# A change to a kernel

A Trainium2 kernel in raw Bass. Each change is traced through the code before it is run; then its result is given, and at the end why.

## The inputs

From the reference program:

~~~python
D_MODEL = 1024
BATCH = 1
SEQ = 512
DEPTH = 2
GRID_W = 64
CTX_LEN = 256
HEAD_DIM = 64
A_HEADS = 8
A_KV_HEADS = 2
B_HEADS = 8
WIN_R = 8
WIN_C = 16
C_HEADS = 4
C_DK = 128
C_DV = 128
CONV_K = 5
CHUNK = 64
Q_BLOCK = 128
D_FF = 4 * D_MODEL
N_BRANCH = 3
ROPE_BASE = 10000.0
EPS = 1e-6
A_Q = A_HEADS * HEAD_DIM
A_KV = A_KV_HEADS * HEAD_DIM
B_W = B_HEADS * HEAD_DIM
C_K = C_HEADS * C_DK
C_V = C_HEADS * C_DV
BRANCH_W = A_Q
IN_SPLITS = (A_Q, A_KV, A_KV, B_W, B_W, B_W, 2 * C_K + C_V, C_V, 2 * C_HEADS, 2 * C_HEADS, N_BRANCH * D_MODEL)
IN_OFFSETS = [int(o) for o in np.cumsum(IN_SPLITS)[:-1]]
N_IN = sum(IN_SPLITS)
F32 = jnp.float32
kernel_name = 'hybrid_dit_gqa_natten_gdelta'
_drawn_inputs = setup_inputs
def setup_inputs(seed: int = 0) -> dict:
    key = jax.random.key(seed)
    ks = jax.random.split(key, 24)
    def nrm(k, shape, scale):
        return scale * jax.random.normal(k, shape, F32)
    def gain(k, shape):
        return 1.0 + 0.02 * jax.random.normal(k, shape, F32)
    dt = jnp.exp(jax.random.uniform(ks[10], (DEPTH, 2, C_HEADS), F32, math.log(1e-3), math.log(1e-1)))
    return {
        'x': nrm(ks[0], (BATCH, SEQ, D_MODEL), 1.0),
        'c': nrm(ks[1], (BATCH, D_MODEL), 1.0),
        'ctx': nrm(ks[2], (BATCH, CTX_LEN, D_MODEL), 1.0),
        'c_ctx': nrm(ks[3], (D_MODEL,), 1.0),
        'w_mod': nrm(ks[4], (DEPTH, D_MODEL, 6 * D_MODEL), 0.5 * D_MODEL ** -0.5),
        'b_mod': nrm(ks[5], (DEPTH, 6 * D_MODEL), 0.01),
        'norm_mix': gain(ks[6], (DEPTH, D_MODEL)),
        'w_in': nrm(ks[7], (DEPTH, D_MODEL, N_IN), D_MODEL ** -0.5),
        'q_norm_a': gain(ks[8], (DEPTH, HEAD_DIM)),
        'k_norm_a': gain(ks[9], (DEPTH, HEAD_DIM)),
        'rpb_b': nrm(ks[11], (DEPTH, B_HEADS, 2 * WIN_R - 1, 2 * WIN_C - 1), 0.1),
        'conv_c': nrm(ks[12], (DEPTH, CONV_K, 2 * C_K + C_V), CONV_K ** -0.5),
        'a_log_c': jnp.log(jax.random.uniform(ks[13], (DEPTH, 2, C_HEADS), F32, 1.0, 16.0)),
        'dt_bias_c': dt + jnp.log(-jnp.expm1(-dt)),
        'o_norm_c': gain(ks[14], (DEPTH, C_DV)),
        'w_branch': nrm(ks[15], (DEPTH, N_BRANCH, BRANCH_W, D_MODEL), BRANCH_W ** -0.5),
        'w_out': nrm(ks[16], (DEPTH, D_MODEL, D_MODEL), D_MODEL ** -0.5),
        'norm_ffn': gain(ks[17], (DEPTH, D_MODEL)),
        'w_ffn1': nrm(ks[18], (DEPTH, D_MODEL, D_FF), D_MODEL ** -0.5),
        'w_ffn2': nrm(ks[19], (DEPTH, D_FF, D_MODEL), D_FF ** -0.5),
        'norm_final': gain(ks[20], (D_MODEL,)),
    }
def setup_inputs(seed=0):
    import zlib
    import numpy as np
    out = dict(_drawn_inputs(seed))
    spreads = {}
    factors = {'b_mod': 2.698,
     'norm_mix': 8.0,
     'q_norm_a': 8.0,
     'k_norm_a': 8.0,
     'rpb_b': 23.861,
     'o_norm_c': 8.0,
     'norm_ffn': 4.414,
     'norm_final': 8.768}
    for name, (base, spread) in spreads.items():
        noise = np.random.default_rng([zlib.crc32(name.encode()), seed]).standard_normal(out[name].shape)
        drawn = base * np.exp(spread * noise) if base else spread * noise
        out[name] = jnp.asarray(drawn.astype(out[name].dtype))
    for name, factor in factors.items():
        out[name] = (out[name] * factor).astype(out[name].dtype)
    return out
~~~

## The kernel

This version passes the check below. Parts that the changes do not touch are left out, as marked.

~~~python
from contextlib import ExitStack
import numpy as np
import concourse.bass as bass
from concourse import mybir
F32 = mybir.dt.float32
F32R = mybir.dt.float32r
ALU = mybir.AluOpType
ACT = mybir.ActivationFunctionType
AX = mybir.AxisListType
P = 128
D = 1024
KC = D // P
LAT, CTX = 512, 256
TOK = LAT + CTX
TT, LT = TOK // P, LAT // P
DEPTH = 2
GRID_W, ROWS = 64, LAT // 64
HD = 64
A_H, A_KV, B_H, C_H = 8, 2, 8, 4
WIN_R, WIN_C = 8, 16
CONV = 5
FF = 4 * D
EPS = 1e-6
NEG = -1e30
SCALE = HD ** -0.5
O_QA, O_KA, O_VA, O_QB, O_KB, O_VB, O_QKV, O_Z, O_BETA, O_A, O_GATE = (
    int(v) for v in np.cumsum([0, 512, 128, 128, 512, 512, 512, 1536, 512, 8, 8]))
SLOT = KC * P
NRAW, NSPL = 3, 3
# ... lines 30 to 36 stand in the diff
    i = np.arange(P)
    same = (i[:, None] // 64) == (i[None, :] // 64)
    c[:, C_ID:C_ID + P] = np.eye(P)
# ... lines 40 to 49 left out
    freq = (10000.0 ** (-np.arange(0, HD // 2, 2, dtype=np.float32) / np.float32(HD // 2))).astype(np.float32)
    pair = (i % HD) // 2
    pos = np.where((pair < 16)[:, None], (t // GRID_W)[None, :], (t % GRID_W)[None, :]).astype(np.float32)
# ... lines 53 to 63 stand in the diff
        self.sem = ctx.enter_context(nc.semaphore(name))
        self.n, self.book, self.name = 0, book, name
    def mark(self, *key, by=1):
        self.n += by
        self.book[(self.name,) + key] = self.n
        return self.sem, by
    def at(self, *key):
# ... lines 71 to 77 stand in the diff
            return ctx.enter_context(nc.sbuf_tensor(name, shape, F32))
        def sig(name):
            return Signal(nc, ctx, name, book)
# ... lines 81 to 83 left out
        cst = sb("cst", [P, C_N])
        pcols = sb("pcols", [P, 2, P])
        ccol = sb("ccol", [P, KC, 32])
# ... lines 87 to 93 stand in the diff
        R = sb("R", [P, RN])
        fh, fl = (nc.alloc_sbuf_tensor_at(n, [P, 2, GF, TOK], F32R, offset=r_at + 4 * o)
                  for n, o in (("fh", 0), ("fl", 2 * GF * TOK)))
        PS = [ctx.enter_context(nc.psum_tensor(f"ps{i}", [P, 1024], F32)) for i in range(4)]
        def r(at, *shape):
            n = int(np.prod(shape))
            v = R[:, at:at + n]
            if len(shape) == 2:
                v = v.rearrange("p (a b) -> p a b", a=shape[0])
            if len(shape) == 3:
                v = v.rearrange("p (a b c) -> p a b c", a=shape[0], b=shape[1])
            return v
        ident, ones, blk, rot = (cst[:, c:c + P] for c in (C_ID, C_ONE, C_BLK, C_ROT))
        oC, oA, oB = r(0, 4, TOK), r(3072, 4, TOK), r(6144, 4, TOK)
        S0 = 9216
# ... lines 109 to 115 left out
        U0 = 15360
# ... lines 117 to 132 left out
        abc = sb("abc", [P, 2, 8])
        qk = r(S0, 6, TOK)
        va = r(S0 + 4608, TT, 128)
# ... lines 136 to 151 stand in the diff
        NG = FF // P // GF
# ... lines 153 to 165 left out
        ps_full = [ctx.enter_context(nc.semaphore(f"ps_full{i}")) for i in range(4)]
        ps_free = [ctx.enter_context(nc.semaphore(f"ps_free{i}")) for i in range(4)]
        w_full = [ctx.enter_context(nc.semaphore(f"w_full{i}")) for i in range(NRAW)]
        params_in, cond_in, consts_in = sig("params_in"), sig("cond_in"), sig("consts_in")
# ... lines 170 to 176 stand in the diff
            n = turn["n"]
            turn["n"] += 1
            book[("ps",) + key] = n
            if n >= 4:
                pe.wait_ge(ps_free[n % 4], 2 * (n // 4))
            return PS[n % 4]
        def full(*key):
            n = book.get(("ps",) + key, 0) if book["final"] else 0
            return ps_full[n % 4], n // 4 + 1
        def filled(*key):
            return ps_full[book[("ps",) + key] % 4], 1
        def pair(*key):
            return PS[book.get(("ps",) + key, 0) % 4]
        def free(*key, by=2):
            return ps_free[book.get(("ps",) + key, 0) % 4], by
        def read(*key):
            n = book.get(("ps",) + key, 0) if book["final"] else 0
            return ps_free[n % 4], 2 * (n // 4 + 1)
# ... lines 195 to 202 stand in the diff
        c_order = [4, 5, 6, 7, 8, 9, 10, 11, 0, 1, 2, 3]
        def mod_slot(l, i):
            cb, kk = divmod(i, 4)
            src = a["w_mod"][l, :, 512 * cb:512 * cb + 512].rearrange("(p k) n -> p k n", k=KC)
# ... lines 207 to 245 left out
        where, counts = {}, [0] * NRAW
        order = []
# ... lines 248 to 267 left out
        def _(pe):
            turn["n"] = 0
            mm, tr = nc.tensor.matmul, nc.tensor.transpose
# ... lines 271 to 293 left out
            def modulation_columns(l, cb):
                pe.wait_ge(*read("mod", l, cb))
                ps = take(pe, "modT", l, cb)
                tr(ps[:, 0:P], mrow[:, :], ident).then_inc(*filled("modT", l, cb))
            def b_project(l, x):
                name, m = ("qb", "kb", "vb")[x // 4], x % 4
                key = (name if x < 8 else "vbT", l, m)
                project(key, weights(pe, l, name, m), TOK if l == 0 or x >= 4 else LAT)
# ... lines 302 to 348 stand in the diff
                    pe.wait_ge(*act_done.at("sq", l, which, k))
                    for t0, t1 in ((0, LAT), (LAT, TOK))[:1 if ntok == LAT else 2]:
                        last = mm(ps[:, t0:t1], ones, sq_n[:, k % 2, t0:t1], start=(k == 0), stop=(k == KC - 1))
                    if k < KC - 1:
                        last.then_inc(*pe_done.mark("ss", l, which, k))
                last.then_inc(*filled("ss", l, which))
            pe.wait_ge(*consts_in.at())
            for l in range(DEPTH):
# ... lines 357 to 415 left out
                for s in range(TT):
# ... lines 417 to 468 left out
                    for c in range(2):
# ... lines 470 to 483 left out
                        for d in range(2):
                            t, cc, n = tiles[d][s], (c if d == 0 else 1 - c), 2 * s + c
                            lo, hi = 64 * cc, 64 * cc + 64
                            S = state[:, n % 2, :, :]
# ... lines 488 to 519 left out
                for j in range(6):
# ... lines 521 to 525 left out
                    last.then_inc(*filled("ass", l, j))
                    b_project(l, 2 * j)
                    pe.wait_ge(*dve_done.at("qkn", l, j))
                    ps = take(pe, "rot", l, j)
# ... lines 530 to 537 stand in the diff
                    slot_read(l, "gate", x, "gate", l, x)
# ... lines 539 to 544 left out
                    last.then_inc(*filled("br", l, x))
# ... lines 546 to 568 left out
            tr(ps[:, 0:KC], prow[0:KC, :], ident[0:KC, 0:KC]).then_inc(*filled("params", DEPTH))
            norm(DEPTH, "fin", LAT)
            pe.wait_ge(*act_done.at("fin", KC - 1))
            for t in range(LT):
                ps = take(pe, "fin", t)
                for k in range(KC):
                    last = tr(ps[:, k * P:k * P + P], fin_T[:, k, t * P:t * P + P], ident)
# ... lines 576 to 607 stand in the diff
            for t in range(TT):
                src = a["x"][0, t * P:t * P + P, :] if t < LT else a["ctx"][0, (t - LT) * P:(t - LT) * P + P, :]
                sp.dma_start(r(S0 + 1024 * t, 1024), src).then_inc(*x_in[t].mark(by=16))
            for n, (l, name, i, kn, pieces, _) in enumerate(slots):
                if n >= NRAW:
                    before = slots[n - NRAW][:3]
                    if slots[n - NRAW][5]:
                        sp.wait_ge(*pool_done.at("wlo", *before))
# ... lines 616 to 628 left out
        def _(act):
# ... lines 630 to 668 left out
            for l in range(DEPTH):
# ... lines 670 to 728 left out
                for s in range(TT):
# ... lines 730 to 750 left out
                    for c in range(2):
                        for d in range(2):
                            n, lo = 2 * s + c, 64 * (c if d == 0 else 1 - c)
# ... lines 754 to 770 left out
                A(vraw[:, 0, :], pair("vaT", l)[:, 0:TOK], ACT.Copy).then_inc(*free("vaT", l))
                act.wait_ge(*full("va", l))
                A(flat(va), pair("va", l)[:, 0:TOK], ACT.Copy).then_inc(*free("va", l))
                act.wait_ge(*read("va", l))
                for j in range(6):
                    n = TOK if j >= 4 else nt
                    if j:
# ... lines 778 to 784 stand in the diff
                        n = TOK if x >= 4 else nt
# ... lines 786 to 799 stand in the diff
                    if x >= 2:
                        act.wait_ge(*dve_done.at("merge", l, x - 2))
                    A(gsig[:, x % 2, 0:nt], pair("gate", l, x)[:, 0:nt], ACT.Sigmoid).then_inc(*free("gate", l, x))
                for k in range(KC):
                    act.wait_ge(*dve_done.at("merge", l, 23))
                    A(hh[:, k, 0:nt], mT[:, k, 0:nt], ACT.Copy).then_inc(*act_done.mark("mhi", l, k))
# ... lines 806 to 829 left out
        def _(dve):
            V = nc.vector
            def norm(l, which, ntok):
# ... lines 833 to 838 left out
                for k in range(KC + 1):
# ... lines 840 to 847 left out
                    if k:
                        dve.wait_ge(*act_done.at("hhi", l, which, k - 1))
# ... lines 850 to 885 stand in the diff
                    dve.wait_ge(*full("modT", *((l, cb - 1) if cb else (0, 11))))
# ... lines 887 to 899 left out
            def norm_gain(l, w):
                dve.wait_ge(*read("modT", l, 6 * w + 3))
# ... lines 902 to 908 stand in the diff
# ... lines 909 to 921 left out
                W = TOK + 4
# ... lines 923 to 946 left out
                for p in range(15):
                    if p < 12:
# ... lines 949 to 952 left out
                        for q in range(CONV):
                            tap = pcol[:, R_CONV + 12 * q + j:R_CONV + 12 * q + j + 1]
                            if q == 0:
                                ins = V.tensor_scalar(cacc[:, j % 2, 0:W], craw[:, j % 2, 0:W], tap, None, ALU.mult)
                            else:
                                dve.wait_ge(*dve_done.at("tap", l, j, q - 1))
                                ins = V.scalar_tensor_tensor(out=cacc[:, j % 2, 0:W], in0=craw[:, j % 2, q:q + W],
# ... lines 960 to 985 left out
# ... lines 986 to 992 stand in the diff
# ... lines 993 to 1012 left out
                        V.tensor_tensor(pbuf[d], pbuf[d], p2buf[d], ALU.mult).then_inc(*dve_done.mark("A", l, s, d))
# ... lines 1014 to 1027 left out
                            V.tensor_tensor(flat(xbuf[d]), pair("X", l, s, d, i)[:, 0:512], flat(xbuf[d]), ALU.add)\
# ... lines 1029 to 1055 left out
                to = TT if l == 0 else LT
# ... lines 1057 to 1072 left out
                for j in range(6):
# ... lines 1074 to 1083 left out
                    dve.wait_ge(*pool_done.at("cos", l, j))
                    dve.wait_ge(*read("rot", l, j))
                    V.tensor_tensor(qk[:, j, 0:LAT], rtmp[:, 0, :], rtmp[:, 1, :], ALU.add)\
                        .then_inc(*dve_done.mark("rope", l, j))
                    for m in {4: (0,), 5: (1, 2, 3)}.get(j, ()):
                        dve.wait_ge(*full("vb", l, m))
# ... lines 1090 to 1097 stand in the diff
                    dve.wait_ge(*read("gate", l, x))
                    g, acc = gsig[:, x % 2, 0:nt], mT[:, dc, 0:nt]
                    V.tensor_tensor(g if n else acc, pair("br", l, x)[:, 0:nt], g, ALU.mult).then_inc(*free("br", l, x))
                    dve.wait_ge(*read("br", l, x))
                    if n:
                        V.tensor_tensor(acc, acc, g, ALU.add).then_inc(*dve_done.mark("merge", l, x))
# ... lines 1104 to 1138 left out
        def _(pool):
            G = nc.gpsimd
# ... lines 1141 to 1165 left out
            def split(l, name, i=0):
# ... lines 1167 to 1169 left out
                G.tensor_tensor(slot_view(wl, n % NSPL, l, name, i), w,
                                slot_view(wh, n % NSPL, l, name, i).bitcast(F32), ALU.subtract)\
                    .then_inc(*pool_done.mark("wlo", l, name, i))
            def normed(l, which, ntok):
                pool.wait_ge(*dve_done.at("rs", l, which))
                for k in range(KC):
                    if k >= 3:
                        pool.wait_ge(*(act_done.at("fin", k - 3) if which == "fin" else dve_done.at("h", l, which, k - 3)))
                    G.tensor_tensor(ht[:, k % 3, 0:ntok], xT[:, k, 0:ntok], rs_n[:, 0:ntok], ALU.mult)\
                        .then_inc(*pool_done.mark("hx", l, which, k))
            for l in range(DEPTH):
                load_params(l)
            for l in range(DEPTH):
                nt = TOK if l == 0 else LAT
                if l:
                    pool.wait_ge(*dve_done.at("g", l - 1))
                for u, name in enumerate(("a_log_c", "dt_bias_c")):
                    pool.dma_start(abc[:, u, :], a[name][l].rearrange("(a d) h -> a (d h)", a=1).to_broadcast([P, 8]))\
                        .then_inc(*abc_in.mark(l, by=16))
# ... lines 1189 to 1193 left out
                pool.wait_ge(*pool_done.at("hx", l, "mix", KC - 1))
                pool.dma_start(x_store, R[:, XT0:RN]).then_inc(*spilled.mark(l, by=16))
                split(l, "ba")
# ... lines 1197 to 1215 stand in the diff
# ... lines 1216 to 1255 left out
                to = TT if l == 0 else LT
# ... lines 1257 to 1269 left out
                for j in range(6):
                    pool.wait_ge(*dve_done.at("qkn", l, j))
                    if j:
                        pool.wait_ge(*dve_done.at("rope", l, j - 1))
                    G.tensor_tensor(rtmp[:, 1, :], qk[:, j, 0:LAT], cst[:, C_COS:C_COS + LAT], ALU.mult)\
                        .then_inc(*pool_done.mark("cos", l, j))
                    for x in (2 * j + 2, 2 * j + 3):
                        if x < 12:
# ... lines 1278 to 1302 stand in the diff
                for i in range(8):
# ... lines 1304 to 1315 left out
_INS = ["x", "c", "ctx", "c_ctx", "w_mod", "b_mod", "norm_mix", "w_in", "q_norm_a", "k_norm_a", "rpb_b", "conv_c",
        "a_log_c", "dt_bias_c", "o_norm_c", "w_branch", "w_out", "norm_ffn", "w_ffn1", "w_ffn2", "norm_final"]
# ... lines 1318 to 1327 stand in the diff
    arrays = {k: np.ascontiguousarray(inputs[k]) for k in _INS}
    arrays["consts"] = constants()
    book = {"final": False}
# ... lines 1331 to 1336 left out
~~~

## The check

Each version is built for the chip and then run in the instruction-level simulator with its race detector on. The run must end, and the outputs must be finite and agree with the reference within bounds. A version can fail by a data race, a semaphore race, a deadlock, NaN or inf, wrong values, a read of memory that it has not written, or a refusal by the build. The simulator fills memory that was never written with NaN and refuses most reads of bytes that still belong to an earlier tile. The race detector takes semaphore waits and drains, with what follows from them, as order. Queue order serves between TensorE's matmuls and transposes, except in the row-tile case below; on another engine it does not order a compute instruction's write after an earlier compute instruction's read, whatever the distance. It also counts as data races, when nothing orders them, two engines on one PSUM bank and 32-partition quadrant, reads included; two matmuls from different row tiles of one tiling mode into one bank and quadrant; and two Pool instructions in which different Q7 cores both read or both write the same 16 partitions, the cores being counted from each operand's start partition. A wait on an engine's compute instruction covers its earlier compute instructions. Most reads of SBUF or PSUM bytes last written under another tensor's name are refused, padding included.

## Change 1, to the kernel above

~~~diff
--- before.py
+++ after.py
@@ -30,7 +30,7 @@
 GF = 4
 C_ID, C_ONE, C_BLK, C_ROT, C_UI, C_LI, C_US, C_LS, C_COS, C_SIN, C_MASK = (
     int(v) for v in np.cumsum([0, P, P, P, P, P, P, P, P, LAT, LAT]))
-C_N = C_MASK + GRID_W
+C_N = C_MASK + 3 * 32
 R_BMOD, R_MIX, R_FFN, R_CONV, R_ONORM, R_QN, R_KN, R_FIN = 0, 48, 56, 64, 124, 125, 126, 127
 def constants():
     c = np.zeros((P, C_N), np.float32)
@@ -53,11 +53,13 @@
     ang = pos * freq[pair % 16][:, None]
     c[:, C_COS:C_COS + LAT] = np.cos(ang)
     c[:, C_SIN:C_SIN + LAT] = np.sin(ang)
-    col = i % GRID_W
-    c0 = np.clip(col - WIN_C // 2, 0, GRID_W - WIN_C)
-    kc = np.arange(GRID_W)
-    inside = (kc[None, :] >= c0[:, None]) & (kc[None, :] < c0[:, None] + WIN_C)
-    c[:, C_MASK:C_MASK + GRID_W] = np.where(inside, 0.0, NEG)
+    half = i // 64
+    for pat, (q0, k0) in enumerate(((2, 1), (0, 0), (6, 4))):
+        col = 8 * (q0 + half) + i % 8
+        c0 = np.clip(col - WIN_C // 2, 0, GRID_W - WIN_C)
+        kcol = np.repeat(8 * (k0 + np.arange(4)), 8) + np.tile(np.arange(8), 4)
+        inside = (kcol[None, :] >= c0[:, None]) & (kcol[None, :] < c0[:, None] + WIN_C)
+        c[:, C_MASK + 32 * pat:C_MASK + 32 * pat + 32] = np.where(inside, 0.0, NEG)
     return c
 class Signal:
     def __init__(self, nc, ctx, name, book):
@@ -71,7 +73,7 @@
         if self.book["final"]:
             return self.sem, self.book[(self.name,) + key]
         return self.sem, 1
-def program(nc, a, out, scratch, toeplitz, x_store, book):
+def program(nc, a, out, x_store, book):
     book["final"] = book.get("final", False)
     with ExitStack() as ctx:
         def sb(name, shape):
@@ -87,7 +89,7 @@
         modcs = sb("modcs", [P, 2, 48, 2])
         gains = sb("gains", [P, 2, 2, KC, 2])
         small = sb("small", [P, 64])
-        eps = sb("eps", [P, 1])
+        eps = sb("eps", [P, 2])
         XT0, RN = 21504, 27648
         r_at = nc.sbuf_base if not callable(nc.sbuf_base) else nc.sbuf_base()
         r_at = (r_at + 31) // 32 * 32
@@ -136,16 +138,18 @@
         asq, arr = r(6144, TOK), r(6144 + TOK, TOK)
         rtmp = r(6144 + 2 * TOK, 2, LAT)
         qB, kB, vB = r(S0 + 5376, 4, TOK), r(S0 + 8448, 4, TOK), r(S0 + 11520, TT, 512)
-        prob = r(S0 + 14592, 2, TOK)
-        probT = r(S0 + 16128, 3, TT, P)
-        ebias = r(S0, 2, 14, GRID_W)
-        stat = sb("stat", [P, 2, 4])
+        vS = r(S0 + 14592, 3, 512)
+        vraw = r(S0 + 16128, 2, TOK)
+        prob = {"A": [r(6144 + 2 * TOK * b, 2, TOK) for b in range(2)],
+                "B": [r(S0 + at, 2, 512) for at in (3584, 17152)]}
+        probT = {"A": r(S0 + 16128, 2, TT, P), "B": r(S0 + 16128, 2, 4, P)}
+        ebias = r(S0, 4, 3, 256)
+        eraw = r(S0 + 3072, 2, 8, 32)
+        stat = sb("stat", [P, 4, 4])
         mT = r(S0, KC, TOK)
         gsig = r(S0 + 6144, 2, TOK)
-        vraw = prob
         prow = sb("prow", [P, P])
         craw_c = sb("craw_c", [P, 2, KC])
-        bpad = R[0:B_H * 15, U0 + 10240:U0 + 10240 + 127]
         mrow = sb("mrow", [P, P])
         tiles = ([4, 5, 0, 1, 2, 3], [5, 4, 3, 2, 1, 0])
         masks = {k: cst[:, c:c + P] for k, c in (("UI", C_UI), ("LI", C_LI), ("US", C_US), ("LS", C_LS))}
@@ -170,7 +174,8 @@
         spilled, x_back = sig("spilled"), sig("x_back")
         x_in = [sig(f"x_in{t}") for t in range(TT)]
         act_done, dve_done, pool_done, pe_done = sig("act_done"), sig("dve_done"), sig("pool_done"), sig("pe_done")
-        abc_in, rpb_in, pad_out, skew_out, out_done, e_in = (sig(n) for n in ("abc_in", "rpb_in", "pad_out", "skew_out", "out_done", "e_in"))
+        abc_in, out_done = sig("abc_in"), sig("out_done")
+        e_in = [sig(f"e_in{u}") for u in range(2)]
         block = ctx.enter_context(nc.Block())
         turn = {"n": 0, "w": 0}
         def take(pe, *key):
@@ -195,8 +200,14 @@
         def read_first(*key):
             sem, n = read(*key)
             return sem, n - 1
-        def att_items(l):
-            return [(h, t) for h in range(A_H) for t in range(TT if l == 0 else LT)]
+        def att_pairs(l):
+            return [(br, hp, t) for br in "AB" for hp in range(A_H // 2) for t in range(TT if l == 0 else LT)]
+        def key_tiles(br, t):
+            return 2 if t >= LT else (TT if br == "A" else 4)
+        def score_ps(l, p):
+            return (PS[0], PS[1]) if att_pairs(l)[p][0] == "A" else (PS[p % 2][:, 0:512], PS[p % 2][:, 512:1024])
+        def by_window(v):
+            return v.rearrange("p (r g c) -> p g r c", r=8, g=8)
         w_in = a["w_in"]
         def cols(w, l, c0, n=P, r0=0, rn=KC):
             return w[l, r0 * P:(r0 + rn) * P, c0:c0 + n].rearrange("(k p) n -> p k n", p=P)
@@ -302,47 +313,82 @@
                 slot_read(l, name, m, *key)
                 if x >= 9:
                     turn_values(("vb", l, m - 1), vraw[:, (m - 1) % 2, :], read("vbT", l, m - 1), vB)
+                    turn_shifted(l, m - 1)
             def turn_values(key, src, i, into):
                 pe.wait_ge(*i)
                 ps = take(pe, *key)
                 for t in range(TT):
                     last = tr(ps[:, t * P:t * P + P], src[:, t * P:t * P + P], ident)
                 last.then_inc(*filled(*key))
-            def attention(l, br):
-                q, k, v = (qk, qk, va) if br == "A" else (qB, kB, vB)
-                work = att_items(l)
-                for i in range(len(work) + 4):
-                    if i < len(work):
-                        h, t = work[i]
-                        if i == 0:
-                            pe.wait_ge(*(dve_done.at("rope", l, 5) if br == "A" else read("kb", l, 3)))
-                            pe.wait_ge(*(read("va", l) if br == "A" else read("vb", l, 3)))
-                        lo = HD * (h % 2)
-                        kc = 4 + h // 4 if br == "A" else h // 2
-                        qs = q[lo:lo + HD, h // 2, t * P:t * P + P]
-                        ps = take(pe, "S", br, l, i)
-                        if t < LT:
-                            mm(ps[:, 0:LAT], qs, k[lo:lo + HD, kc, 0:LAT], start=True, stop=True)
-                            last = mm(ps[:, LAT:TOK], qs, k[lo:lo + HD, kc, LAT:TOK], start=True, stop=True)
+            def turn_shifted(l, m):
+                ps = take(pe, "vbs", l, m)
+                for i in range(3):
+                    last = tr(ps[:, i * P:i * P + P], vraw[:, m % 2, 64 + i * P:64 + i * P + P], ident)
+                last.then_inc(*filled("vbs", l, m))
+            def attention(l):
+                work = att_pairs(l)
+                for i in range(4):
+                    pe.wait_ge(ps_free[i], 2 * ((turn["n"] - i + 3) // 4))
+                for p in range(len(work) + 2):
+                    if p < len(work):
+                        br, hp, t = work[p]
+                        if p == 0:
+                            pe.wait_ge(*dve_done.at("rope", l, 5))
+                            pe.wait_ge(*read("va", l))
+                        if (br, hp, t) == ("B", 0, 0):
+                            pe.wait_ge(*read("kb", l, 3))
+                            pe.wait_ge(*read("vb", l, 3))
+                            pe.wait_ge(*read("vbs", l, 3))
+                        back = 1 if br == "A" or work[p - 1][0] == "A" else 2
+                        if p:
+                            pe.wait_ge(*act_done.at("exp", l, p - back, 1))
+                        ps = score_ps(l, p)
+                        ctx = (LAT, TOK)
+                        if t >= LT:
+                            runs = ((0, ctx),)
+                        elif br == "A":
+                            runs = ((0, (0, LAT)), (LAT, ctx))
                         else:
-                            last = mm(ps[:, 0:CTX], qs, k[lo:lo + HD, kc, LAT:TOK], start=True, stop=True)
-                        last.then_inc(*filled("S", br, l, i))
-                    if i >= 2:
-                        ps = take(pe, "T", br, l, i - 2)
-                        if i >= 4:
-                            h, t = work[i - 4]
-                            b0 = 0 if t < LT else LT
-                            c0 = HD * (h // 4 if br == "A" else h)
-                            pe.wait_ge(*read("T", br, l, i - 4))
-                            for b in range(b0, TT):
-                                last = mm(ps[0:HD, TOK:TOK + P], v[:, b, c0:c0 + HD], probT[:, (i - 4) % 3, b - b0, :],
-                                          start=(b == b0), stop=(b == TT - 1))
-                        if i - 2 < len(work):
-                            nk = TT if work[i - 2][1] < LT else TT - LT
-                            pe.wait_ge(*dve_done.at("prob", br, l, i - 2))
+                            w0 = (0, 64, 192, 256)[t]
+                            runs = ((0, (w0, w0 + 256)), (256, ctx))
+                        for c0, (n0, n1) in runs:
+                            for u in range(2):
+                                lo = HD * u
+                                q, k = (qk[:, hp, :], qk[:, 4 + hp // 2, :]) if br == "A" else (qB[:, hp, :], kB[:, hp, :])
+                                last = mm(ps[u][:, c0:c0 + n1 - n0], q[lo:lo + HD, t * P:t * P + P], k[lo:lo + HD, n0:n1],
+                                          start=True, stop=True)
+                        last.then_inc(*pe_done.mark("S", l, p))
+                    if p >= 2:
+                        br, hp, t = work[p - 2]
+                        nk = key_tiles(br, t)
+                        pe.wait_ge(*act_done.at("probT", l, p - 2))
+                        pe.wait_ge(*dve_done.at("probT", l, p - 2))
+                        if p >= 3:
+                            pe.wait_ge(*act_done.at("o", l, p - 3))
+                        if br == "A":
+                            vt = [va[:, b, :] for b in range(TT - nk, TT)]
+                        else:
+                            vt = [vB[:, 4, :], vB[:, 5, :]]
+                            if t < LT:
+                                vt = [(vB[:, 0, :], vB[:, 1, :]), (vS[:, 0, :], vS[:, 1, :]),
+                                      (vS[:, 1, :], vS[:, 2, :]), (vB[:, 2, :], vB[:, 3, :])][t] + tuple(vt)
+                        for b in range(nk):
+                            for u in range(2):
+                                c0 = HD * (hp // 2 if br == "A" else 2 * hp + u)
+                                last = mm(PS[3][HD * u:HD * u + HD, 512:512 + P], vt[b][:, c0:c0 + HD],
+                                          probT[br][:, u, b, :], start=(b == 0), stop=(b == nk - 1))
+                        last.then_inc(*pe_done.mark("O", l, p - 2))
+                    if 1 <= p <= len(work):
+                        br, hp, t = work[p - 1]
+                        nk = key_tiles(br, t)
+                        for u in range(2):
+                            pe.wait_ge(*pool_done.at("prob", l, p - 1, u))
                             for b in range(nk):
-                                last = tr(ps[:, b * P:b * P + P], prob[:, i % 2, b * P:b * P + P], ident)
-                        last.then_inc(*filled("T", br, l, i - 2))
+                                to = PS[2][:, 512 * u + P * b:512 * u + P * b + P] if b < 4 else \
+                                    PS[3][:, 256 * u + P * (b - 4):256 * u + P * (b - 4) + P]
+                                last = tr(to, prob[br][(p - 1) % 2][:, u, b * P:b * P + P], ident)
+                            last.then_inc(*pe_done.mark("T", l, p - 1, u))
+                pe.wait_ge(*act_done.at("o", l, len(work) - 1))
             def norm(l, which, ntok):
                 ps = take(pe, "ss", l, which)
                 for k in range(KC):
@@ -530,8 +576,8 @@
                     mm(ps[:, 0:LAT], rot, qk[:, j, 0:LAT], start=True, stop=True).then_inc(*filled("rot", l, j))
                     b_project(l, 2 * j + 1)
                 turn_values(("vb", l, 3), vraw[:, 1, :], read("vbT", l, 3), vB)
-                attention(l, "A")
-                attention(l, "B")
+                turn_shifted(l, 3)
+                attention(l)
                 nt = TOK if l == 0 else LAT
                 for x in range(24):
                     project(("gate", l, x), weights(pe, l, "gate", x), nt)
@@ -576,32 +622,46 @@
                 last.then_inc(*filled("fin", t))
         def spans(n):
             return ((0, LAT, 0), (LAT, TOK, 1))[:1 if n == LAT else 2]
-        def attention(eng, l, br):
-            work = att_items(l)
-            o = oA if br == "A" else oB
-            for i in range(len(work) + 4):
-                if i < len(work):
-                    n = TOK if work[i][1] < LT else CTX
-                    eng.wait_ge(*dve_done.at("nm", br, l, i))
-                    if i >= 2:
-                        eng.wait_ge(*full("T", br, l, i - 2))
-                    nc.scalar.activation(prob[:, i % 2, 0:n], pair("S", br, l, i)[:, 0:n], ACT.Exp, scale=SCALE,
-                                         bias=stat[:, i % 2, 1:2], accum_out=stat[:, i % 2, 2:3])\
-                        .then_inc(*free("S", br, l, i))
-                if i >= 2:
-                    j = i - 2
-                    eng.wait_ge(*full("T", br, l, j))
-                    if i >= 4:
-                        h, t = work[i - 4]
-                        lo = HD * (h % 2)
-                        nc.scalar.activation(o[lo:lo + HD, h // 2, t * P:t * P + P],
-                                             pair("T", br, l, j)[0:HD, TOK:TOK + P], ACT.Copy)\
-                            .then_inc(*free("T", br, l, j, by=1 if j < len(work) else 2))
-                    if j < len(work):
-                        nb = TT if work[j][1] < LT else TT - LT
-                        nc.scalar.activation(probT[:, j % 3, 0:nb, :],
-                                             pair("T", br, l, j)[:, 0:nb * P].rearrange("p (b n) -> p b n", b=nb),
-                                             ACT.Copy).then_inc(*free("T", br, l, j, by=1 if i >= 4 else 2))
+        def attention_scalar(eng, l):
+            work = att_pairs(l)
+            for p in range(len(work) + 2):
+                if p < len(work):
+                    br, hp, t = work[p]
+                    n = key_tiles(br, t) * P
+                    for u in range(2):
+                        eng.wait_ge(*dve_done.at("max", l, p, u))
+                        if p >= 2:
+                            eng.wait_ge(*pe_done.at("T", l, p - 2, u))
+                        if p == len(work) // 2 + 1:
+                            eng.wait_ge(*pe_done.at("O", l, p - 2))
+                        sl = 2 * (p % 2) + u
+                        nc.scalar.activation(prob[br][p % 2][:, u, 0:n], score_ps(l, p)[u][:, 0:n], ACT.Exp,
+                                             bias=stat[:, sl, 0:1], accum_out=stat[:, sl, 2:3])\
+                            .then_inc(*act_done.mark("exp", l, p, u))
+                if p >= 2:
+                    br, hp, t = work[p - 2]
+                    eng.wait_ge(*pe_done.at("O", l, p - 2))
+                    if br == "A" or t >= LT:
+                        o = (oA if br == "A" else oB)[:, hp, t * P:t * P + P]
+                        ps = PS[3][:, 512:512 + P]
+                    else:
+                        o = by_window(oB[:, hp, 0:LAT])[:, 2 * t:2 * t + 2, :, :]
+                        ps = PS[3][:, 512:512 + P].rearrange("p (g r c) -> p g r c", g=2, r=8)
+                    nc.scalar.activation(o, ps, ACT.Copy).then_inc(*act_done.mark("o", l, p - 2))
+                if 1 <= p <= len(work):
+                    br, hp, t = work[p - 1]
+                    nk = key_tiles(br, t)
+                    eng.wait_ge(*pe_done.at("T", l, p - 1, 0))
+                    if p >= 2:
+                        eng.wait_ge(*pe_done.at("O", l, p - 2))
+                    nb = min(nk, 4)
+                    ins = nc.scalar.activation(probT[br][:, 0, 0:nb, :],
+                                               PS[2][:, 0:nb * P].rearrange("p (b n) -> p b n", b=nb), ACT.Copy)
+                    if nk > 4:
+                        eng.wait_ge(*pe_done.at("T", l, p - 1, 1))
+                        ins = nc.scalar.activation(probT[br][:, :, 4:6, :],
+                                                   PS[3][:, 0:512].rearrange("p (u b n) -> p u b n", u=2, b=2), ACT.Copy)
+                    ins.then_inc(*act_done.mark("probT", l, p - 1))
         @block.sync
         def _(sp):
             sp.dma_start(cst[:, :], a["consts"]).then_inc(*consts_in.mark(by=16))
@@ -778,7 +838,8 @@
                         act.wait_ge(*dve_done.at("qkn", l, j - 1))
                     A(asq[:, 0:n], qk[:, j, 0:n], ACT.Square).then_inc(*act_done.mark("asq", l, j))
                     act.wait_ge(*full("ass", l, j))
-                    A(arr[:, 0:n], pair("ass", l, j)[:, 0:n], ACT.Sqrt, scale=1.0 / HD, bias=eps[:, 0:1])\
+                    A(arr[:, 0:n], pair("ass", l, j)[:, 0:n], ACT.Sqrt, scale=1.0 if j < 4 else 1.0 / HD,
+                      bias=eps[:, 1:2] if j < 4 else eps[:, 0:1])\
                         .then_inc(*free("ass", l, j))
                     for x in (2 * j, 2 * j + 1):
                         name, m = ("qb", "kb", "vb")[x // 4], x % 4
@@ -786,14 +847,23 @@
                         high(l, name, m)
                         if x < 8:
                             act.wait_ge(*full(name, l, m))
-                            A((qB, kB)[x // 4][:, m, 0:n], pair(name, l, m)[:, 0:n], ACT.Copy).then_inc(*free(name, l, m))
+                            dst, sc = (qB, kB)[x // 4][:, m, :], (SCALE, 1.0)[x // 4]
+                            A(by_window(dst[:, 0:LAT]).rearrange("p g r c -> p r g c"),
+                              pair(name, l, m)[:, 0:LAT].rearrange("p (r g c) -> p r g c", r=8, g=8), ACT.Copy, scale=sc)\
+                                .then_inc(*free(name, l, m, by=2 if n == LAT else 1))
+                            if n == TOK:
+                                A(dst[:, LAT:TOK], pair(name, l, m)[:, LAT:TOK], ACT.Copy, scale=sc)\
+                                    .then_inc(*free(name, l, m, by=1))
                         else:
                             act.wait_ge(*full("vbT", l, m))
                             if m >= 2:
-                                act.wait_ge(*full("vb", l, m - 2))
-                            A(vraw[:, m % 2, :], pair("vbT", l, m)[:, 0:TOK], ACT.Copy).then_inc(*free("vbT", l, m))
-                attention(act, l, "A")
-                attention(act, l, "B")
+                                act.wait_ge(*full("vbs", l, m - 2))
+                            A(by_window(vraw[:, m % 2, 0:LAT]).rearrange("p g r c -> p r g c"),
+                              pair("vbT", l, m)[:, 0:LAT].rearrange("p (r g c) -> p r g c", r=8, g=8), ACT.Copy)\
+                                .then_inc(*free("vbT", l, m, by=1))
+                            A(vraw[:, m % 2, LAT:TOK], pair("vbT", l, m)[:, LAT:TOK], ACT.Copy)\
+                                .then_inc(*free("vbT", l, m, by=1))
+                attention_scalar(act, l)
                 for x in range(24):
                     high(l, "gate", x)
                     act.wait_ge(*full("gate", l, x))
@@ -850,36 +920,39 @@
                         V.tensor_tensor(hl[:, k - 1, 0:ntok], ht[:, (k - 1) % 3, 0:ntok],
                                         hh[:, k - 1, 0:ntok].bitcast(F32), ALU.subtract)\
                             .then_inc(*dve_done.mark("h", l, which, k - 1))
-            def attention(l, br):
-                work = att_items(l)
-                o = oA if br == "A" else oB
-                for i in range(len(work) + 1):
-                    if i < len(work):
-                        h, t = work[i]
-                        n = TOK if t < LT else CTX
-                        dve.wait_ge(*full("S", br, l, i))
-                        ps = pair("S", br, l, i)
-                        if br == "B" and t < LT:
-                            dve.wait_ge(*pool_done.at("E", l, h))
-                            V.tensor_tensor(ps[:, 0:LAT], ps[:, 0:LAT],
-                                            ebias[:, h % 2, 6 - 2 * t + 0:14 - 2 * t, :].rearrange("p a b -> p (a b)"),
-                                            ALU.add).then_inc(*dve_done.mark("bias", l, i))
-                            dve.wait_ge(*dve_done.at("bias", l, i))
-                        if i >= 2:
-                            dve.wait_ge(*read("S", br, l, i - 2))
-                        V.tensor_reduce(stat[:, i % 2, 0:1], ps[:, 0:n], AX.X, ALU.max, negate=True)\
-                            .then_inc(*dve_done.mark("max", br, l, i))
-                        dve.wait_ge(*dve_done.at("max", br, l, i))
-                        V.tensor_scalar(stat[:, i % 2, 1:2], stat[:, i % 2, 0:1], SCALE, None, ALU.mult)\
-                            .then_inc(*dve_done.mark("nm", br, l, i))
-                    if 1 <= i <= len(work):
-                        j = i - 1
-                        n = TOK if work[j][1] < LT else CTX
-                        dve.wait_ge(*read("S", br, l, j))
-                        V.reciprocal(stat[:, j % 2, 3:4], stat[:, j % 2, 2:3]).then_inc(*dve_done.mark("rsum", br, l, j))
-                        dve.wait_ge(*dve_done.at("rsum", br, l, j))
-                        V.tensor_scalar(prob[:, j % 2, 0:n], prob[:, j % 2, 0:n], stat[:, j % 2, 3:4], None, ALU.mult)\
-                            .then_inc(*dve_done.mark("prob", br, l, j))
+            def attention(l):
+                work = att_pairs(l)
+                for p in range(len(work) + 1):
+                    if p < len(work):
+                        br, hp, t = work[p]
+                        n = key_tiles(br, t) * P
+                        dve.wait_ge(*pe_done.at("S", l, p))
+                        for u in range(2):
+                            ps, sl = score_ps(l, p)[u], 2 * (p % 2) + u
+                            if br == "B" and t < LT:
+                                h = 2 * hp + u
+                                dve.wait_ge(*pool_done.at("E", l, h))
+                                V.tensor_tensor(ps[:, 0:256], ps[:, 0:256], ebias[:, h % 4, (1, 0, 0, 2)[t], :], ALU.add)\
+                                    .then_inc(*dve_done.mark("bias", l, p, u))
+                                dve.wait_ge(*dve_done.at("bias", l, p, u))
+                            if p >= 2:
+                                dve.wait_ge(*act_done.at("exp", l, p - 2, u))
+                            V.tensor_reduce(stat[:, sl, 0:1], ps[:, 0:n], AX.X, ALU.max, negate=True)\
+                                .then_inc(*dve_done.mark("max", l, p, u))
+                        for u in range(2):
+                            sl = 2 * (p % 2) + u
+                            dve.wait_ge(*act_done.at("exp", l, p, u))
+                            if p >= 2:
+                                dve.wait_ge(*pool_done.at("prob", l, p - 2, u))
+                            V.reciprocal(stat[:, sl, 3:4], stat[:, sl, 2:3]).then_inc(*dve_done.mark("rsum", l, p, u))
+                    if p >= 1:
+                        br, hp, t = work[p - 1]
+                        nb = min(key_tiles(br, t), 4)
+                        dve.wait_ge(*pe_done.at("T", l, p - 1, 1))
+                        if p >= 2:
+                            dve.wait_ge(*pe_done.at("O", l, p - 2))
+                        V.tensor_copy(probT[br][:, 1, 0:nb, :], PS[2][:, 512:512 + nb * P].rearrange("p (b n) -> p b n", b=nb))\
+                            .then_inc(*dve_done.mark("probT", l, p - 1))
             def modulation(l, cb):
                 dve.wait_ge(*full("mod", l, cb))
                 if (l, cb) != (0, 0):
@@ -902,7 +975,8 @@
                 V.scalar_tensor_tensor(out=gains[:, l, w, :, :], in0=modcs[:, l, 24 * w + 8:24 * w + 16, :], scalar=1.0,
                                        in1=along(pcols[:, l, R_MIX + 8 * w:R_MIX + 8 * w + 8], 2),
                                        op0=ALU.add, op1=ALU.mult).then_inc(*dve_done.mark("gain", l, w))
-            V.memset(eps[:, :], EPS).then_inc(*dve_done.mark("eps"))
+            V.memset(eps[:, 0:1], EPS)
+            V.memset(eps[:, 1:2], HD * EPS).then_inc(*dve_done.mark("eps"))
             V.memset(ccol[:, :, :], 0.0).then_inc(*dve_done.mark("ccol0"))
             for l in range(DEPTH):
                 nt = TOK if l == 0 else LAT
@@ -986,7 +1060,6 @@
                 dve.wait_ge(*act_done.at("gex0", l))
                 V.tensor_tensor(gex[:, :, 0, :], gex[:, :, 0, :], bg[:, :, 0:8], ALU.mult)\
                     .then_inc(*dve_done.mark("gb", l))
-                dve.wait_ge(*pad_out.at(l))
                 V.memset(state[:, 0, :, :], 0.0).then_inc(*dve_done.mark("S0", l))
                 seen = set()
                 filler, turned = iter(later_mods), None
@@ -1090,8 +1163,11 @@
                         V.tensor_copy(vB[:, :, m * P:m * P + P],
                                       pair("vb", l, m)[:, 0:TOK].rearrange("p (t n) -> p t n", t=TT))\
                             .then_inc(*free("vb", l, m))
-                attention(l, "A")
-                attention(l, "B")
+                        dve.wait_ge(*full("vbs", l, m))
+                        V.tensor_copy(vS[:, :, m * P:m * P + P],
+                                      pair("vbs", l, m)[:, 0:3 * P].rearrange("p (t n) -> p t n", t=3))\
+                            .then_inc(*free("vbs", l, m))
+                attention(l)
                 for x in range(24):
                     dc, n = divmod(x, 3)
                     dve.wait_ge(*full("br", l, x))
@@ -1197,19 +1273,6 @@
                 for p in range(2, 12):
                     split(l, "c", c_order[p])
                 pool.wait_ge(*spilled.at(l))
-                if l:
-                    pool.wait_ge(*e_in.at(l - 1, B_H - 1))
-                G.memset(bpad[:, :], 0.0).then_inc(*pool_done.mark("bpad0", l))
-                pool.wait_ge(*pool_done.at("bpad0", l))
-                pool.dma_start(bpad[:, 48:79], a["rpb_b"][l].rearrange("h r c -> (h r) c"))\
-                    .then_inc(*rpb_in.mark(l, by=16))
-                pool.wait_ge(*rpb_in.at(l))
-                G.tensor_scalar(bpad[:, :], bpad[:, :], 1.0 / SCALE, None, ALU.mult).then_inc(*pool_done.mark("bpad", l))
-                pool.wait_ge(*pool_done.at("bpad", l))
-                pool.dma_start(scratch.rearrange("(r c) -> r c", c=127), bpad[:, :]).then_inc(*pad_out.mark(l, by=16))
-                pool.wait_ge(*pad_out.at(l))
-                skew = bass.AP(scratch.tensor, 63, [[127, B_H * 15], [-1, GRID_W], [1, GRID_W]])
-                pool.dma_start(toeplitz, skew).then_inc(*skew_out.mark(l, by=16))
                 for s in range(TT):
                     for d in range(2):
                         t = tiles[d][s]
@@ -1278,25 +1341,51 @@
                             split(l, ("qb", "kb", "vb")[x // 4], x % 4)
                 for i in range(2):
                     split(l, "gate", i)
-                pool.wait_ge(*skew_out.at(l))
-                per = LT if l else TT
+                work = att_pairs(l)
+                per, na = len(work) // 8, len(work) // 2
+                def bias_load(h):
+                    if h >= 2:
+                        pool.wait_ge(*pool_done.at("E", l, h - 2))
+                    for u in range(2):
+                        for rr in range(8):
+                            src = bass.AP(a["rpb_b"].tensor, ((l * B_H + h) * 15 + 7 - rr) * 31 + 7, [[-1, 8], [31, 8], [1, 24]])
+                            pool.dma_start(eraw[64 * u + 8 * rr:64 * u + 8 * rr + 8, h % 2, :, 8 * u:8 * u + 24], src)\
+                                .then_inc(*e_in[h % 2].mark(l, h, by=16))
                 def bias(h):
-                    if h >= 2:
-                        pool.wait_ge(*read("S", "B", l, per * (h - 1) - 1))
-                    elif h == 0:
-                        pool.wait_ge(*full("S", "A", l, per * A_H - 1))
+                    pool.wait_ge(*e_in[h % 2].at(l, h))
+                    if h >= 4:
+                        pool.wait_ge(*dve_done.at("bias", l, na + per * (h // 2 - 2) + LT - 1, h % 2))
+                    raw = eraw[:, h % 2, :, :].rearrange("p r (g c) -> p g r c", g=4)
+                    for pat, (g0, r0, n) in enumerate(((0, 0, 4), (0, 1, 3), (1, 0, 3))):
+                        m = cst[:, C_MASK + 32 * pat:C_MASK + 32 * pat + 32].rearrange("p (g c) -> p g c", g=4)
+                        e = ebias[:, h % 4, pat, :].rearrange("p (g r c) -> p g r c", g=4, r=8)
+                        mb = m[:, g0:g0 + n, :].unsqueeze(2).to_broadcast([P, n, 8, 8])
+                        ins = G.tensor_tensor(e[:, g0:g0 + n, :, :], raw[:, r0:r0 + n, :, :], mb, ALU.add)
+                    ins.then_inc(*pool_done.mark("E", l, h))
+                for p in range(len(work)):
+                    br, hp, t = work[p]
                     for u in range(2):
-                        src = toeplitz[15 * h + 1 - u:15 * h + 15 - u].rearrange("j c k -> c j k")
-                        pool.dma_start(ebias[u * 64:u * 64 + 64, h % 2, :, :], src).then_inc(*e_in.mark(l, h, by=16))
-                    pool.wait_ge(*e_in.at(l, h))
-                    e = ebias[:, h % 2, :, :]
-                    G.tensor_tensor(e, e, cst[:, C_MASK:C_MASK + GRID_W].unsqueeze(1).to_broadcast([P, 14, GRID_W]), ALU.add)\
-                        .then_inc(*pool_done.mark("E", l, h))
-                for h in range(2):
-                    bias(h)
-                for h in range(2, B_H):
-                    bias(h)
-                pool.wait_ge(*full("T", "B", l, per * B_H + 1))
+                        n, sl = key_tiles(br, t) * P, 2 * (p % 2) + u
+                        pool.wait_ge(*dve_done.at("rsum", l, p, u))
+                        G.tensor_scalar(prob[br][p % 2][:, u, 0:n], prob[br][p % 2][:, u, 0:n], stat[:, sl, 3:4], None,
+                                        ALU.mult).then_inc(*pool_done.mark("prob", l, p, u))
+                    if p == na - 1:
+                        pool.wait_ge(*pe_done.at("S", l, na - 1))
+                        G.memset(ebias[:, :, 1, 192:256], NEG)
+                        G.memset(ebias[:, :, 2, 0:64], NEG)
+                        G.memset(eraw[:, :, :, :], 0.0).then_inc(*pool_done.mark("eraw0", l))
+                        pool.wait_ge(*pool_done.at("eraw0", l))
+                        for h in range(2):
+                            bias_load(h)
+                        for h in range(2):
+                            bias(h)
+                    if br == "B" and hp < 3 and t in (0, 1):
+                        bias_load(2 * hp + 2 + t)
+                    if br == "B" and hp < 3 and t in (2, 3):
+                        bias(2 * hp + t)
+                pool.wait_ge(*pe_done.at("O", l, len(work) - 1))
+                pool.dma_start(a["dbg"][P * l:P * l + P, :], R[:, 0:9216]).then_inc(*spilled.mark(10 + l, by=16))
+                pool.wait_ge(*spilled.at(10 + l))
                 pool.dma_start(R[:, XT0:RN], x_store).then_inc(*x_back.mark(l, by=16))
                 for i in range(2, 24):
                     split(l, "gate", i)
@@ -1318,10 +1407,10 @@
 def build(nc, arrays, book):
     a = {k: nc.dram_tensor(f"in_{k}", v.shape, F32, kind="ExternalInput").ap() for k, v in arrays.items()}
     out = nc.dram_tensor("out_0", (1, LAT, D), F32, kind="ExternalOutput").ap()
-    scratch = nc.dram_tensor("bias_pad", (B_H * 15 * 127,), F32, kind="Internal").ap()
-    toeplitz = nc.dram_tensor("bias_skewed", (B_H * 15, GRID_W, GRID_W), F32, kind="Internal").ap()
+    dbg = nc.dram_tensor("dbg", (2 * P, 9216), F32, kind="Internal").ap()
+    a["dbg"] = dbg
     x_store = nc.dram_tensor("x_store", (P, KC * TOK), F32, kind="Internal").ap()
-    program(nc, a, out, scratch, toeplitz, x_store, book)
+    program(nc, a, out, x_store, book)
 def kernel(**inputs):
     import concourse.bacc as _bacc
     from concourse.bass_utils import run_bass_kernel_spmd as _run
~~~

### Trace

1. The hunks in order.
- `C_N`, `constants`: the mask at `C_MASK` becomes three 32-wide patterns.
- `program` loses `scratch` and `toeplitz`. `eps` grows to `[P, 2]`.
- Buffers in `R`: `vS`, `vraw`, `prob`, `probT`, `ebias`, `eraw` are re-laid; `stat` is `[P,4,4]`; `bpad` is gone.
- `rpb_in`, `pad_out`, `skew_out` go; `e_in` is split in two.
- PE: paired attention in PS[0..3] without `take`; `turn_shifted` fills `vbs`.
- ACT: `attention_scalar`, scaled Sqrt, windowed copies of qB, kB, vraw.
- DVE: new `attention`, copies into `vS`, two `eps` memsets.
- Pool: skew DMAs removed; `bias_load`, `bias` and the `prob` scaling added; a dump `a["dbg"]` from `R[:, 0:9216]`.
- `build`: DRAM tensor `dbg` (256, 9216).

2. Layout with S0 = 9216. `ebias` is 9216..12288, `eraw` 12288..12800, prob B[0] 12800..13824 and `va` 13824..14592. `qB` is 14592..17664, `kB` 17664..20736, `vB` 20736..25344 by formula: S0+11520 = 20736 plus 6*512 = 3072 gives 23808, so `vB` ends at 23808. `vS` is 23808..25344, probT A 25344..26880, probT B 25344..26368, prob B[1] 26368..27392. prob A is 6144..9216, exactly `oB`. All lie below RN = 27648.

3. Do the overlaps at the A to B switch collide? For layer 0 there are 48 pairs, na = 24. prob B[0] covers part of `qk`; exp(24) waits `max` 24, which waits S(24), and PE completes matmuls in order, so S(23) has finished reading `qk`. prob B[1] covers probT A; exp(25) has p == 48//2+1 and waits `O` 23. `probT` of pair 24 is written at iteration 25 after `O` 23, on ACT and DVE alike. The `ebias` and `eraw` memsets wait S(23). The first `oB` write is `o` 24, after O(24), while prob A was last read by T(23). All close.

4. PSUM. Branch A scores: u=0 in PS[0], u=1 in PS[1]; branch B uses the two banks of PS[p%2]. The two row tiles (lo 0 and 64) thus write different banks at once, and a later pair waits `exp` p-back before reuse. T goes to PS[2] bank u and bank 0 of PS[3], O to bank 1 of PS[3]. ACT reads PS[2] bank 0 after T(.,0) while PE writes PS[2] bank 1 and PS[3] bank 0; ACT touches PS[3] bank 0 only after T(.,1), and DVE PS[2] bank 1 only then. T(p-1) follows the two `probT` p-2 waits and O follows `act_done.at("o", l, p - 3)`. The O groups u=0 and u=1 sit in different quadrants, so their start flags do not clear each other. No bank conflict.

5. Entry and exit. `2 * ((turn["n"] - i + 3) // 4)` is twice the number of takes of residue i, all freed. At the end PE waits the last `o`, after both last `probT`, before `gate` reuses PS. Closes.

6. Deadlock? PE at iteration p: S(p) needs exp(p-1) or exp(p-2); O(p-2) needs `probT` p-2 from iteration p-1 of ACT and DVE; T(p-1) needs Pool `prob` p-1, which needs `rsum`, then exp(p-1). exp(25) needs O(23), which PE issues after S(25), and S(25) has back = 2, hence exp(23). For the `vbs` takes, sequence ass5, vbT2, vb1, vbs1, rot5, vbT3, vb2 reuses vb1's buffer, freed by DVE after rope5, whose rot5 is already filled. `bias(4)` on Pool at hp=1, t=2 waits the DVE bias of pair 27, already passed. Last trip: `bias(7)` at hp=2, t=3 precedes the hp=3 pairs. No cycle.

7. `e_in`: each head's sixteen DMAs raise its semaphore by 256, waited at the full count. `bias_load(h)` waits `E` h-2, whose instruction follows the wait for that earlier batch. Two batches never share an open count. Source offsets: lowest 0 (rr=7, partition 7), highest within a head 14*31+7+23 = 464, inside 465. Closes.

8. Values. Branch A's q is divided by sqrt(sum + 64 eps) = 8 rms, which supplies SCALE; branch B's q copy scales by SCALE. Key windows start at 0, 64, 192, 256, so k0 = 0, 1, 3, 4; t=1 and t=2 share pattern 0, t=0 uses 1 and t=3 uses 2. NEG fills group 3 of pattern 1 and group 0 of pattern 2, the groups skipped by `bias`. These agree with the clipped window; all eight rows are in reach. `stat` column 2 is rewritten by exp(p) after `max` p, later on DVE than reciprocal p-2.

9. Copy frees: `vbT` has two copies of by=1, sum 2; `qb` in layer 1 uses by=2. The removed `pad_out` wait went with its producer. New ACT operands have three free dimensions and fp32 PSUM reads. Nothing printed refuses these.

10. The dump. Pool issues:
`pool.wait_ge(*pe_done.at("O", l, len(work) - 1))`
`pool.dma_start(a["dbg"][P * l:P * l + P, :], R[:, 0:9216])`.
It reads oC, oA and all of oB (6144..9216). Who writes oB last? ACT, at iteration len(work)+1: `eng.wait_ge(*pe_done.at("O", l, p - 2))` and then `nc.scalar.activation(o, ps, ACT.Copy)` marking `o` 47. In layer 0, pair 47 is (B, 3, 5), so the destination is `oB[:, 3, 640:768]`, R columns 6144+2304+640 = 9088 to 9216, inside the DMA source.

11. Is there an order between them? Both start from the same event, PE finishing O(47). Does Pool wait on `act_done` `o` 47? Its waits in the attention loop are `rsum`, `S`, `eraw0`, `E`, `e_in` and DVE `bias`; the last `rsum` covers ACT up to exp(47), which precedes `o` 47. The later `spilled.at(10 + l)` wait covers the DMA's end, not its start. PE's wait on `o` 47 is on another engine. So ACT's write and the DMA's read of columns 9088..9216 are unordered on every schedule. The `x_back` DMA writes 21504 upward and does not touch `oB`; only the dump is exposed.

12. A possible second fault in the dump. `fh` is a separate tensor placed over R words 0..6144. If layer 0's FFN fills its context columns, and nothing in layer 1 rewrites them under `R` before attention, which there writes only latent columns of `oA`, the dump reads bytes last written under `fh`. The FFN lines are left out, and this comes a layer later.

13. Weighing. The attention rewrite holds its order on the printed lines. The dump races with ACT's last `oB` copy in layer 0, certain by the wait graph and met before the possible aliasing read in layer 1. The forecast is a data race between the Pool-issued DMA read and the ACT write of `oB`.

Verdict before the run: it fails with a data race (chance of passing: 4 in 100).

### Result

The version was refused by the build.

~~~text
ValueError: I-27827: neuron-cc cannot compile the DMA traced at kernel.py:1352. Its source access pattern on in_rpb_b is [[-1, 8], [31, 8], [1, 24]] ([step, count] in elements, after Bass reshaped it to match the other side), starting at element 224. Dim 0 has a step of -1, and only a later dim may step backwards through DRAM. Issue one DMA for each step of dim 0, or copy in forward order and reorder afterwards (a matmul with a flipped identity reverses the partitions of finite values).
  line 1424, in kernel: r = _run(nc, [{f"in_{k}": v for k, v in arrays.items()}], core_ids=[0])
~~~

## Trying a fix

The build refuses the `in_rpb_b` source in `bias_load`: dim 0 is `[-1, 8]`, then `[31, 8]` and `[1, 24]`. Element 224 is 7*31+7, the case `l = h = rr = 0`. The eight partitions of `eraw` need columns shifted downwards, and partitions must be dim 0. Step 7 checked only bounds. The old skew kept -1 in dim 1. A repair must reverse before SBUF: one DRAM copy per layer, rows in dim 0 and -1 in dim 1, then forward loads. One DMA per partition would need 128 per head. No other printed pattern steps backwards. Steps 10 and 11 also hold: the dump needs a wait on ACT's last `o`. Against step 12's possible aliasing it should read only the layer's live columns.

~~~diff
--- before.py
+++ after.py
@@ -175,5 +175,5 @@
         x_in = [sig(f"x_in{t}") for t in range(TT)]
         act_done, dve_done, pool_done, pe_done = sig("act_done"), sig("dve_done"), sig("pool_done"), sig("pe_done")
-        abc_in, out_done = sig("abc_in"), sig("out_done")
+        abc_in, out_done, flip_out = sig("abc_in"), sig("out_done"), sig("flip_out")
         e_in = [sig(f"e_in{u}") for u in range(2)]
         block = ctx.enter_context(nc.Block())
@@ -1274,4 +1274,6 @@
                     split(l, "c", c_order[p])
                 pool.wait_ge(*spilled.at(l))
+                back = bass.AP(a["rpb_b"].tensor, l * B_H * 15 * 31 + 7, [[31, B_H * 15], [-1, 8], [1, 24]])
+                pool.dma_start(a["flipped"][l * B_H * 15:(l + 1) * B_H * 15], back).then_inc(*flip_out.mark(l, by=16))
                 for s in range(TT):
                     for d in range(2):
@@ -1349,5 +1351,6 @@
                     for u in range(2):
                         for rr in range(8):
-                            src = bass.AP(a["rpb_b"].tensor, ((l * B_H + h) * 15 + 7 - rr) * 31 + 7, [[-1, 8], [31, 8], [1, 24]])
+                            j0 = (l * B_H + h) * 15 + 7 - rr
+                            src = a["flipped"][j0:j0 + 8].rearrange("j c k -> c j k")
                             pool.dma_start(eraw[64 * u + 8 * rr:64 * u + 8 * rr + 8, h % 2, :, 8 * u:8 * u + 24], src)\
                                 .then_inc(*e_in[h % 2].mark(l, h, by=16))
@@ -1376,4 +1379,5 @@
                         G.memset(eraw[:, :, :, :], 0.0).then_inc(*pool_done.mark("eraw0", l))
                         pool.wait_ge(*pool_done.at("eraw0", l))
+                        pool.wait_ge(*flip_out.at(l))
                         for h in range(2):
                             bias_load(h)
@@ -1385,5 +1389,7 @@
                         bias(2 * hp + t)
                 pool.wait_ge(*pe_done.at("O", l, len(work) - 1))
-                pool.dma_start(a["dbg"][P * l:P * l + P, :], R[:, 0:9216]).then_inc(*spilled.mark(10 + l, by=16))
+                pool.wait_ge(*act_done.at("o", l, len(work) - 1))
+                pool.dma_start(a["dbg"][P * l:P * l + P, :].rearrange("p (a t) -> p a t", a=12)[:, :, 0:nt],
+                               r(0, 12, TOK)[:, :, 0:nt]).then_inc(*spilled.mark(10 + l, by=16))
                 pool.wait_ge(*spilled.at(10 + l))
                 pool.dma_start(R[:, XT0:RN], x_store).then_inc(*x_back.mark(l, by=16))
@@ -1410,4 +1416,5 @@
     dbg = nc.dram_tensor("dbg", (2 * P, 9216), F32, kind="Internal").ap()
     a["dbg"] = dbg
+    a["flipped"] = nc.dram_tensor("bias_flipped", (DEPTH * B_H * 15, 8, 24), F32, kind="Internal").ap()
     x_store = nc.dram_tensor("x_store", (P, KC * TOK), F32, kind="Internal").ap()
     program(nc, a, out, x_store, book)
~~~

The DRAM copy steps 31, -1, 1 and the loads step 24, 192, 1, so every dim 0 goes forward and each partition gets the same 24 columns. `flip_out` orders copy before loads, and each layer has its own rows. The dump now waits for ACT's last `o` and in layer 1 leaves out context columns. The risk is a race or an aliased read in the rest of the rewrite, which the refusal hid; the left-out lines weigh most. Chance of passing: 66 in 100.

The patched version gave wrong values.

~~~text
output 0 (1, 512, 1024): relative error 3.776e-01 (under 2e-2 is asked for); farthest at (0, 55, 641): 21.126646041870117 for -11.59533405303955
~~~

### A second try, on top of the first

The refusal is gone, no race shows, and output 0 has relative error 3.776e-01: the first fault hid a wrong layout. `by_window` splits stored columns as `(r g c)` and only permutes the view. For `oB` that is right, since `oB` stays in token order. For `dst` and `vraw`, the copy then undoes it with `p g r c -> p r g c`, so token column 64r+8g+c lands at 64r+8g+c. The key starts 0, 64, 192, 256, the masks, `vS` and the output copy all take column 64g+8r+c. Query tile `t` thus holds rows 2t and 2t+1 where groups 2t and 2t+1 are meant. Step 8 took the reordering for granted. Splitting these two destinations as `(g r c)` supplies it; changing `by_window` would spoil `oB`.

~~~diff
--- before.py
+++ after.py
@@ -849,5 +849,5 @@
                             act.wait_ge(*full(name, l, m))
                             dst, sc = (qB, kB)[x // 4][:, m, :], (SCALE, 1.0)[x // 4]
-                            A(by_window(dst[:, 0:LAT]).rearrange("p g r c -> p r g c"),
+                            A(dst[:, 0:LAT].rearrange("p (g r c) -> p r g c", g=8, r=8),
                               pair(name, l, m)[:, 0:LAT].rearrange("p (r g c) -> p r g c", r=8, g=8), ACT.Copy, scale=sc)\
                                 .then_inc(*free(name, l, m, by=2 if n == LAT else 1))
@@ -859,5 +859,5 @@
                             if m >= 2:
                                 act.wait_ge(*full("vbs", l, m - 2))
-                            A(by_window(vraw[:, m % 2, 0:LAT]).rearrange("p g r c -> p r g c"),
+                            A(vraw[:, m % 2, 0:LAT].rearrange("p (g r c) -> p r g c", g=8, r=8),
                               pair("vbT", l, m)[:, 0:LAT].rearrange("p (r g c) -> p r g c", r=8, g=8), ACT.Copy)\
                                 .then_inc(*free("vbT", l, m, by=1))
~~~

Queries, keys and values of branch B now lie by column group, 64 columns each, as the window starts, `ebias` patterns and `vS` offsets expect, and the output copy returns them to token order. Bytes written, waits and increments stay the same, so no new race comes from the patch. The bias index 7-c+x and the three patterns agree on recount. What remains is a second value fault behind this one, in the bias or in left-out lines. Chance of passing: 90 in 100.

The patched version passed the check.

The run passes with the bias flip and both corrected layouts in place, so the patch cures the refusal and the wrong values for the check; it was not run on a chip. No run tested the dump's wait on `o` 47 alone. The dump's trim rests on a guess at left-out FFN lines and gives up layer 1's context columns. "Step 7 checked only bounds" holds for the source pattern alone: the step also counts `e_in`. "A repair must reverse before SBUF" is too strong: the build's message also allows one DMA for each step of dim 0, or a forward copy that is reordered afterwards.

## Why change 1 failed

The deciding rule for the refusal comes from the build's message: a DRAM pattern may step backwards only in a later dim. The earlier passing kernel also stepped by -1, but in a later dim: `[[127, B_H * 15], [-1, GRID_W], [1, GRID_W]]`. Its partition dim went forward when the loads read `toeplitz`.

The second fault turns on another rule: a `rearrange` names how the stored elements are split, and permuting the names changes the view and not the storage. Permuting back yields the stored order again, so a copy through such a view reorders nothing. To store by column group while the source is read in token order, the destination must itself be split as `(g r c)`. Before the change there was no such order to keep: queries, keys and values of branch B stayed in token order, and the bias and mask were laid out for it.

On a chip. The build refuses this version, so no program exists and nothing reaches a chip.

The trace in hindsight. Step 7 went wrong. It took the very pattern `[[-1, 8], [31, 8], [1, 24]]`, computed its lowest and highest offsets (0 and 464, both right) and wrote "Closes". It never asked about the sign of dim 0. Step 9 then wrote "Nothing printed refuses these" after looking at the ACT operands.

Step 8 missed the second fault. It checked window starts, patterns and scales, which are right, but did not follow one token through `by_window` and the `rearrange` after it. The wrong values after the first try came from that layout.

Steps 10 and 11 trace a separate fault: Pool waits `O` 47 and not `o` 47, so the dump of `R[:, 0:9216]` is unordered against the last ACT copy into `oB`. The printed waits support it, but no run showed it: the build refusal came before any race report, and the first try already added the wait. The patched version keeps the dump, ordered and cut to the live columns; whether step 12's aliasing would have occurred was not tested. Step 13 forecast a data race as the result, and this was wrong: the build refused the version before any race could be reported.

To carry over. When a change writes a DRAM-side DMA pattern by hand, check the sign of each step and which dim carries it, not only the lowest and highest offset: this build refuses a backward step in dim 0. When it reorders data through a view, follow one element to its stored column.
